# A change to a kernel

A Trainium2 kernel in raw Bass. Each change is traced through the code before it is run; then its result is given, and at the end why.

## The inputs

From the reference program:

~~~python
D_MODEL = 1024
BATCH = 1
SEQ = 256
DEPTH = 2
HEAD_DIM = 64
N_HEADS = D_MODEL // HEAD_DIM
SB_HEADS = N_HEADS // 4
DIL_HEADS = N_HEADS - SB_HEADS
DIL_PATTERNS = ((128, 1), (512, 4), (2048, 16))
DIL_GROUP_HEADS = DIL_HEADS // len(DIL_PATTERNS)
OUT_WIDTH = (SB_HEADS + DIL_GROUP_HEADS) * HEAD_DIM
BLOCK = 128
N_BUCKETS = 32
MAX_DISTANCE = 2048
D_FF = 2816
RWKV_HEAD = 64
RWKV_HEADS = D_MODEL // RWKV_HEAD
D_DECAY_LORA = 64
D_AAA_LORA = 64
D_GATE_LORA = 160
NORM_EPS = 1e-6
GN_EPS = 64e-5
NEG_INF = -1e30
N_EVEN = (DEPTH + 1) // 2
N_ODD = DEPTH // 2
D_PLE = 256
D_POOL = 512
D_CONV = D_MODEL - D_POOL
POOL_WINDOWS = (2, 4, 8, 16)
N_POOL_GROUPS = len(POOL_WINDOWS)
POOL_GROUP_DIM = D_POOL // N_POOL_GROUPS
CONV_WIDTH = 31
D_IN_PROJ = D_POOL + 2 * D_CONV
D_FF_DENSE = 2816
N_EXPERTS = 8
TOP_K = 2
D_FF_EXPERT = 3584
N_DENSE = (DEPTH + 1) // 2
N_MOE = DEPTH // 2
DEEPNORM_ALPHA = (2.0 * DEPTH) ** 0.25
DEEPNORM_BETA = (8.0 * DEPTH) ** -0.25
def setup_inputs(seed=0):
    out = dict(first_inputs(seed))
    for name, value in second_inputs(seed + 1).items():
        if name != "x":
            out[name + "_2"] = value
    return out
def setup_inputs(seed=0):
    import zlib
    import numpy as np
    out = dict(_drawn_inputs(seed))
    spreads = {}
    factors = {'attn_q_norm': 7.901,
     'attn_k_norm': 7.716,
     'rw_w1': 8.0,
     'rw_w2': 8.0,
     'rw_a2': 2.903,
     'rw_kk': 80.579,
     'rw_lnx_b': 8.0,
     'pool_scale_2': 23.347,
     'conv_b_2': 6.582,
     'conv_ln_g_2': 27.573,
     'conv_ln_b_2': 29.994}
    for name, (base, spread) in spreads.items():
        noise = np.random.default_rng([zlib.crc32(name.encode()), seed]).standard_normal(out[name].shape)
        drawn = base * np.exp(spread * noise) if base else spread * noise
        out[name] = __import__('jax').numpy.asarray(drawn.astype(out[name].dtype))
    for name, factor in factors.items():
        out[name] = (out[name] * factor).astype(out[name].dtype)
    return out
~~~

## The kernel

This version passes the check below. Parts that the changes do not touch are left out, as marked.

~~~python
from contextlib import ExitStack
import numpy as np
import concourse.bass as bass
from concourse import mybir
F32 = mybir.dt.float32
F32R = mybir.dt.float32r
ALU = mybir.AluOpType
ACT = mybir.ActivationFunctionType
AX_X = mybir.AxisListType.X
P = 128
D = 1024
T = 256
KT = D // P
TT = T // P
# ... lines 15 to 19 left out
HEAD = 64
# ... lines 21 to 29 left out
RW_CHUNK = 64
# ... lines 31 to 70 left out
        at = CONST_AT[name]
# ... lines 72 to 83 left out
    before = (row < col).astype(np.float32)
# ... lines 85 to 148 left out
    def step(self, name):
        self.count += 1
        if self.counted:
            assert self.value[name] == self.count, (name, self.value[name], self.count)
        else:
            assert name not in self.value, name
            self.value[name] = self.count
        return self.semaphore, 1
    def at(self, name):
        return self.semaphore, self.value[name] if self.counted else 1
# ... lines 159 to 200 left out
        self.bank = [ctx.enter_context(nc.psum_tensor(f"bank{i}", [P, 512], F32)) for i in range(8)]
# ... lines 202 to 210 left out
        self.src_hi, self.src = track("source_hi_ready"), track("source_ready")
# ... lines 212 to 245 left out
        self.slot, self.landing, self.before = [], [], []
# ... lines 247 to 265 left out
        at = CONST_AT[name]
# ... lines 267 to 272 left out
        at = slice((j % HALVES) * HALF, (j % HALVES + 1) * HALF)
        return self.w_hi[:, at], self.w_lo[:, at]
    def taken(self, name, i, part=1):
# ... lines 276 to 278 left out
def raw_half(k, j):
    n, part = k.halves[j]
# ... lines 281 to 284 left out
        before = [j for j, (m, _) in enumerate(k.halves) if m < n]
# ... lines 286 to 291 left out
def split_hi(k, name, i, part=None):
    for j in ahead(k, name, i, part, k.hi_done):
# ... lines 294 to 297 left out
        k.act.copy(k.weights(j)[0], raw_half(k, j)).then_inc(k.w_hi_ready, 1)
        k.hi_done = j + 1
def split_lo(k, name, i, part=None):
# ... lines 301 to 308 left out
def mm(k, dst, lhsT, rhs, start, stop, shared=False):
    return k.pe.matmul(dst, lhsT, rhs, start=start, stop=stop, skip_group_check=shared)
def mm3(k, dst, w, at, src, src_at, start, stop, shared, moving_weights=False):
    for i, (a, b) in enumerate(((0, 0), (0, 1), (1, 0))):
        lhsT, rhs = (src[b][:, src_at], w[a][:, at]) if moving_weights else (w[a][:, at], src[b][:, src_at])
        ins = mm(k, dst, lhsT, rhs, start and i == 0, stop and i == 2, shared)
    return ins
def source_hi(k, fill, i, piece, width=T, src_hi=None):
    src_hi = src_hi or k.src_hi
    k.act.copy(blk(k.source[0], i, width), piece).then_inc(*src_hi.step((fill, i)))
def source_lo(k, fill, i, piece, width=T, src_hi=None, src=None):
    src_hi, src = src_hi or k.src_hi, src or k.src
    k.dve.wait_ge(*src_hi.at((fill, i)))
    k.dve.tensor_tensor(blk(k.source[1], i, width), piece, blk(k.source[0], i, width).bitcast(F32),
                        ALU.subtract).then_inc(*src.step((fill, i)))
# ... lines 324 to 330 left out
        ins = mm(k, k.bank[bank][:, 0:T], k.con("ones"), blk(k.sq, i), i == 0, i == n_k - 1)
# ... lines 332 to 348 left out
        ins = mm(k, k.bank[bank][:, 0:T], k.con("ones"), blk(z, i), i == 0, i == n_k - 1)
# ... lines 350 to 385 left out
def ffn_tensor(k, f, tr, names, first, n, late=False):
    gate_name, up_name, down_name = names
    src = k.all_src if f == "all" else k.src
    for i in range(n):
        banks = [k.bank[4 + 2 * (i % 2)], k.bank[5 + 2 * (i % 2)]]
        for part, name in ((0, gate_name), (1, up_name)):
            for s in range(2):
# ... lines 393 to 395 left out
                for b in range(2):
# ... lines 397 to 400 left out
                    for k4 in range(KT // 2):
                        kt = s * KT // 2 + k4
                        if i == 0 and part == 0 and b == 0:
                            k.pe.wait_ge(*src.at((f, kt)))
# ... lines 405 to 428 left out
def ffn_scalar(k, f, tr, names, first, n, late=False, scaled=False):
    product = "product" if late or scaled else "bank"
    gate_name, up_name, down_name = names
    for i in range(n):
# ... lines 433 to 436 left out
        for b in range(2):
            j = 2 * (i % 2) + b
            piece = blk(k.act_buf, j)
            if late:
                k.act.wait_ge(*tr.hidden.at((f, i, b, "gate")))
                k.act.activation(piece, piece, ACT.Silu).then_inc(*tr.gates.step((f, i, b, "silu")))
            else:
# ... lines 444 to 446 left out
                k.act.activation(piece, k.bank[4 + j][:, 0:T], ACT.Silu).then_inc(*tr.gates.step((f, i, b, "silu")))
# ... lines 448 to 450 left out
            k.act.copy(blk(k.hidden[0], j), piece).then_inc(*tr.gates.step((f, i, b, "hi")))
# ... lines 452 to 454 left out
def ffn_vector(k, f, tr, names, first, n, late=False, scale=None):
    gate_name, up_name, down_name = names
    for i in range(n):
# ... lines 458 to 461 left out
        for b in range(2):
            j = 2 * (i % 2) + b
            piece, bank = blk(k.act_buf, j), k.bank[4 + j]
# ... lines 465 to 490 left out
def residual_vector(k, f, tr, names, first, n, scale):
    for c in range(KT):
        if c % 2 == 0:
            k.dve.wait_ge(*down_done(k, f, tr, names, first, n, c))
        k.dve.scalar_tensor_tensor(blk(k.x, c), k.bank[c // 2][:, (c % 2) * T:(c % 2 + 1) * T], scale, blk(k.x, c),
                                   ALU.mult, ALU.add).then_inc(*k.x_added.step((f, c)))
def deep_residual_vector(k, f, tr, names, first, n, z):
    for c in range(KT):
        if c % 2 == 0:
            k.dve.wait_ge(*down_done(k, f, tr, names, first, n, c))
        k.dve.scalar_tensor_tensor(blk(z, c), blk(k.x, c), ALPHA, k.bank[c // 2][:, (c % 2) * T:(c % 2 + 1) * T],
                                   ALU.mult, ALU.add).then_inc(*tr.hidden.step((f, "z", c)))
# ... lines 503 to 506 left out
EXPERT_UNITS = D_FF_EXPERT // CHUNK
# ... lines 508 to 523 left out
def half_ffn_vector(k, which):
    f = f"half{which}"
    for i in range(KT):
        k.dve.wait_ge(*k.src_hi.at((f, i)))
        k.dve.scalar_tensor_tensor(blk(k.source[1], i), blk(k.x, i), k.col("ffn_norm", which * KT + i),
                                   blk(k.source[0], i).bitcast(F32), ALU.mult, ALU.subtract)\
            .then_inc(*k.src.step((f, i)))
    ffn_vector(k, f, k.ffn, FFN_NAMES, which * FFN_UNITS, FFN_UNITS, True)
    residual_vector(k, f, k.ffn, FFN_NAMES, which * FFN_UNITS, FFN_UNITS, 0.5)
def project_tensor(k, name, i, bank, fill=None, tokens_first=False):
    for s in range(2):
        jh = k.half[name, i, s]
        k.pe.wait_ge(k.w_ready, jh + 1)
        for j in range(2):
            for k4 in range(KT // 2):
                kt = s * KT // 2 + k4
                if fill is not None and j == 0:
                    k.pe.wait_ge(*k.src.at((fill, kt)))
# ... lines 542 to 562 left out
        at = 3 * A
# ... lines 564 to 580 left out
def attention_tensor(k):
# ... lines 582 to 628 left out
    for u in range(2):
        row_product_tensor(k, "attn_w_out", u, k.source, 2 * u,
                           lambda s: k.pe.wait_ge(*k.src.at(("merged", 2 * u + s))), u == 0, u == 1)
def stick_scores_tensor(k, a, h):
    rows, block, bank = slice(HEAD * (h % 2), HEAD * (h % 2) + HEAD), h // 2, k.bank[h]
# ... lines 634 to 638 left out
    bank, soft = k.bank[h], a.slot[h][:, N_LOGIT:2 * N_LOGIT]
# ... lines 640 to 644 left out
def stick_values_tensor(k, a, h):
    rows, bank, wt = slice(HEAD * (h % 2), HEAD * (h % 2) + HEAD), k.bank[h], a.slot[h][:, 3 * N_LOGIT:4 * N_LOGIT]
# ... lines 647 to 649 left out
    mm(k, bank[rows, P:T], a.V[:, D + h * HEAD:D + (h + 1) * HEAD], wt[:, T:N_LOGIT], False, True, True)\
        .then_inc(*k.at_mm.step(("stick_values", h)))
def dilated_logits_tensor(k, a, j, tt, slot):
    rows = slice(HEAD * (j % 2), HEAD * (j % 2) + HEAD)
# ... lines 654 to 657 left out
    elif slot == 0:
# ... lines 659 to 663 left out
        ins = mm(k, k.bank[2 * slot + g // per_bank][:, a0:a0 + n_keys],
                 a.Q[rows, block * T + tt * P:block * T + (tt + 1) * P], a.K[rows, block * T:block * T + n_keys], True, True)
# ... lines 666 to 669 left out
def attention_scalar(k):
# ... lines 671 to 676 left out
    for i in range(12):
        split_both(split_hi, k, "attn_w_in", i)
        k.act.wait_ge(*k.taken("attn_w_in", i))
        if i == 2 or i >= 9:
            block = 0 if i == 2 else i - 8
            for tt in range(TT):
                ins = k.act.copy(a.V[:, tt * D + block * T:tt * D + (block + 1) * T],
                                 k.bank[4 + i % 2][:, tt * T:(tt + 1) * T])
        else:
            ins = k.act.copy((a.Q, a.K)[i][:, 0:2 * T] if i < 2 else a.unit(i), k.bank[4 + i % 2][:, :])
# ... lines 687 to 704 left out
        if i == 4:
            for h in range(SB_HEADS):
                rows = slice(HEAD * (h % 2), HEAD * (h % 2) + HEAD)
                k.act.wait_ge(*k.at_mm.at(("stick_values", h)))
                k.act.copy(a.merged[rows, h // 2 * T:(h // 2 + 1) * T], k.bank[h][rows, 0:T])\
                    .then_inc(*k.at_act.step(("stick_values", h)))
        for u in NORM_AFTER.get(i, ()):
# ... lines 712 to 714 left out
            k.act.activation(a.norm_tiles(u)[0], k.bank[6 + u % 2][:, :], ACT.Sqrt, bias=k.con("eps_rms"),
                             scale=1.0 / HEAD).then_inc(*k.at_act.step(("root", u)))
    for j0 in (0, 2):
# ... lines 718 to 725 left out
        for slot, (j, tt) in enumerate(tasks):
            n = N_GROUPS * (tt + 1)
            pt = a.slot[slot][:, N_GROUPS * T:2 * N_GROUPS * T]
            for p0 in range(0, n, 4):
                m = min(4, n - p0)
                k.act.wait_ge(*k.at_mm.at(("turned", j, tt, p0 // 4)))
                k.act.copy(pt[:, p0 * P:(p0 + m) * P], k.bank[2 * slot + p0 // 4][:, 0:m * P])\
                    .then_inc(*k.at_act.step(("turned", j, tt, p0 // 4)))
        for slot, (j, tt) in enumerate(tasks):
            rows = slice(HEAD * (j % 2), HEAD * (j % 2) + HEAD)
            at = (2 + j // 2) * T + tt * P
            k.act.wait_ge(*k.at_mm.at(("values", j, tt)))
            k.act.copy(a.merged[rows, at:at + P], k.bank[2 * slot][rows, 0:P])\
# ... lines 739 to 744 left out
def attention_vector(k):
# ... lines 746 to 750 left out
    for i in range(12):
        split_both(split_lo, k, "attn_w_in", i)
        if i == 3:
            for h in range(SB_HEADS):
# ... lines 755 to 760 left out
                k.dve.tensor_tensor(soft, soft, absz, ALU.add).then_inc(*k.at_dve.step(("soft1", h)))
# ... lines 762 to 783 left out
    for j0 in (0, 2):
        tasks = [(j, tt) for j in (j0, j0 + 1) for tt in (1, 0)]
        for slot, (j, tt) in enumerate(tasks):
# ... lines 787 to 792 left out
            for i, a0 in enumerate(range(0, width, per_bank * n_keys)):
                n_c = min(per_bank * n_keys, width - a0)
                ins = k.dve.scalar_tensor_tensor(w4[:, a0:a0 + n_c], k.bank[2 * slot + i][:, 0:n_c], SCALE,
                                                 a.bias[:, off + a0:off + a0 + n_c], ALU.mult, ALU.add)
# ... lines 797 to 815 left out
    for c in range(KT):
        if c == 0:
            k.dve.wait_ge(*k.taken("attn_w_out", 1))
        k.dve.scalar_tensor_tensor(blk(k.x, c), k.bank[c // 2][:, (c % 2) * T:(c % 2 + 1) * T], 1.0, blk(k.x, c),
                                   ALU.mult, ALU.add).then_inc(*k.x_added.step(("attn", c)))
def attention_gpsimd(k):
# ... lines 822 to 827 left out
    for j in range(GROUP_HEADS):
        ins = k.pool.tensor_tensor(a.bias[:, j * w3:(j + 1) * w3], a.bias[:, j * w3:(j + 1) * w3], a.dmask, ALU.add)
# ... lines 830 to 835 left out
class RwkvTiles:
    def __init__(self, k):
# ... lines 838 to 842 left out
        self.states = k.arena[:, 9 * A:9 * A + PAIRS * 4 * HEAD]
        at = 9 * A + 4 * T
        self.WC = k.arena[:, at:at + KT * T // RW_CHUNK]
        self.VN = k.arena[:, 10 * A:11 * A]
# ... lines 847 to 853 left out
        self.ar = k.arena[:, 0:2 * A].rearrange("p (w x) -> p w x", w=2)
# ... lines 855 to 858 left out
def rwkv_project_tensor(k, name, u, q, which, src):
# ... lines 860 to 864 left out
    bank = k.bank[4 + q % 4]
    for j in range(2):
        for kt in range(KT):
            if j == 0 and u == 0:
                k.pe.wait_ge(*k.rw_dve.at((which, kt)))
            ins = mm(k, bank[:, j * T:(j + 1) * T], w[:, kt * CHUNK + j * P:kt * CHUNK + (j + 1) * P], blk(src, kt),
                     kt == 0, kt == KT - 1)
    ins.then_inc(*k.raw_taken.step((name, u)))
def head_sums_tensor(k, u, src, ready, done):
    ready()
    for j in range(2):
        ins = mm(k, k.bank[u][:, j * T:(j + 1) * T], k.con("head_ones"), blk(src, 2 * u + j), True, True)
# ... lines 877 to 881 left out
def turn_values_tensor(k, t, u, q):
    k.pe.wait_ge(*k.rw_act.at(q - 4))
    k.pe.wait_ge(*k.rw_act.at(values_at("project", u)))
    for j in range(2):
        for s in range(TT):
            ins = k.pe.transpose(k.bank[4 + q % 4][:, (2 * j + s) * P:(2 * j + s + 1) * P],
                                 blk(t.v, 2 * u + j)[:, s * P:(s + 1) * P], k.con("ident"))
    ins.then_inc(*k.rw_mm.step(("values", u)))
def rwkv_tensor(k):
# ... lines 891 to 894 left out
    w_in, w_out = k.raw_unit("lora_in", 0, P, 2 * KT * HEAD), k.raw_unit("lora_out", 0, HEAD, 2 * D)
    k.pe.wait_ge(*k.landed(k.unit["lora_in", 0]))
    for i, which in enumerate((1, 4)):
        for kt in range(KT):
            k.pe.wait_ge(*k.rw_dve.at((which, kt)))
            ins = mm(k, k.bank[4 + q % 4][0:HEAD, 0:T], w_in[:, (i * KT + kt) * HEAD:(i * KT + kt + 1) * HEAD],
# ... lines 901 to 904 left out
    for i in range(2):
        k.pe.wait_ge(*k.rw_act.at(i))
        for c in range(0, KT, 2):
            if q >= 4:
                k.pe.wait_ge(*k.rw_act.at(q - 4))
            for j in range(2):
                ins = mm(k, k.bank[4 + q % 4][:, j * T:(j + 1) * T],
                         w_out[:, i * D + (c + j) * P:i * D + (c + j + 1) * P], t.lora[0:HEAD, i * T:(i + 1) * T],
# ... lines 913 to 950 left out
    for kt in range(0, KT, PAIRS):
# ... lines 952 to 963 left out
def rwkv_scalar(k):
# ... lines 965 to 969 left out
    for i, func in enumerate((ACT.Tanh, ACT.Copy)):
        k.act.wait_ge(*(k.rw_mm.at("lora") if i == 0 else k.raw_taken.at(("lora_in", 0))))
        k.act.activation(t.lora[0:HEAD, i * T:(i + 1) * T], k.bank[4 + q % 4][0:HEAD, 0:T], func)\
            .then_inc(*k.rw_act.step(q))
        q += 1
    for i, (dst, offset) in enumerate(((t.ld, "rw_w0"), (t.a, "rw_a0"))):
        for c in range(0, KT, 2):
            k.act.wait_ge(*(k.raw_taken.at(("lora_out", 0)) if i == 1 and c == KT - 2 else k.rw_mm.at(("out", q))))
            for j in range(2):
                ins = k.act.activation(blk(dst, c + j), k.bank[4 + q % 4][:, j * T:(j + 1) * T], ACT.Sigmoid,
# ... lines 980 to 983 left out
    for u in range(4):
        k.act.wait_ge(*k.raw_taken.at(("rw_wk", u)))
        k.act.copy(unit_of(t.kx, u), k.bank[4 + q % 4][:, :]).then_inc(*k.rw_act.step(q))
# ... lines 987 to 998 left out
    for u in range(4):
        k.act.wait_ge(*k.raw_taken.at(("rw_wr", u)))
        k.act.copy(unit_of(t.r, u), k.bank[4 + q % 4][:, :]).then_inc(*k.rw_act.step(q))
# ... lines 1002 to 1005 left out
    for c in range(0, KT, 2):
        k.act.wait_ge(*(k.raw_taken.at(("gate_out", 0)) if c == KT - 2 else k.rw_mm.at(("out", q))))
        k.act.copy(t.g[:, c * T:(c + 2) * T], k.bank[4 + q % 4][:, :]).then_inc(*k.rw_act.step(q))
        q += 1
    for what, u in VALUES:
        k.act.wait_ge(*(k.raw_taken.at(("rw_wv", u)) if what == "project" else k.rw_mm.at(("values", u))))
        k.act.copy(unit_of(t.v if what == "project" else t.VN, u), k.bank[4 + q % 4][:, :]).then_inc(*k.rw_act.step(q))
        q += 1
    k.act.wait_ge(*k.rw_act.at(q - 1))
    for kt in range(0, KT, PAIRS):
# ... lines 1016 to 1020 left out
def rwkv_vector(k):
# ... lines 1022 to 1030 left out
    def mixed(which, i):
        for kt in range(KT):
            dve.scalar_tensor_tensor(blk(t.xm[i], kt), blk(t.xx, kt), k.col("rw_mix", which * KT + kt),
                                     blk(k.xn, kt), ALU.mult, ALU.add).then_inc(*k.rw_dve.step((which, kt)))
# ... lines 1035 to 1040 left out
    for u in range(4):
        dve.wait_ge(*k.rw_act.at(2 + u))
        for c in (2 * u, 2 * u + 1):
            ins = dve.tensor_tensor_scan(blk(t.cum, c), k.con("restart"), blk(t.ld, c), 0.0, ALU.mult, ALU.add)
# ... lines 1045 to 1049 left out
    for u in range(4):
# ... lines 1051 to 1054 left out
        for c in (2 * u, 2 * u + 1):
            ins = dve.tensor_scalar(blk(t.tmp, c), blk(t.a, c), -1.0, k.col("rw_ka", c), ALU.add, ALU.mult)
        ins.then_inc(*ve.step(("ka", u)))
        dve.wait_ge(*ve.at(("ka", u)))
        dve.scalar_tensor_tensor(unit_of(t.kx, u), unit_of(t.tmp, u), 1.0, unit_of(t.kx, u), ALU.add, ALU.mult)\
# ... lines 1060 to 1094 left out
    for kt in range(0, KT, PAIRS):
        together(*(pair_vector(k, t, kt + i, i) for i in range(PAIRS)))
    for u in range(4):
        split_lo(k, "rw_wo", u)
        k.dve.wait_ge(*k.raw_taken.at(("rw_wo", u)))
        for j in range(2):
            c = 2 * u + j
            k.dve.tensor_tensor(blk(k.x, c), blk(k.x, c), k.bank[4 + u][:, j * T:(j + 1) * T], ALU.add)\
# ... lines 1103 to 1112 left out
    for kt in range(0, KT, PAIRS):
# ... lines 1114 to 1118 left out
N_MAT = 2 * TT
C = RW_CHUNK
QUADRANTS = ((0, 0), (1, 1), (0, 1), (1, 0))
def half_columns(z, size, which):
    return z.rearrange("p (q w b) -> p q w b", w=2, b=size)[:, :, which, :]
def dense(z, size):
    return z.rearrange("p (q b) -> p q b", b=size)
def part(i):
    return slice(i * HEAD, (i + 1) * HEAD)
class PairTiles:
    def __init__(self, k, t, kt, slot):
        first, second = t.homes[slot]
        self.sc_cols = first[:, 0:4 * N_MAT * C]
        self.sc = self.sc_cols.rearrange("p (m i w t) -> p m i w t", i=2, m=N_MAT, w=2)
        self.MabT, self.MrbT = self.sc[:, :, 0, 0, :], self.sc[:, :, 0, 1, :]
        self.MakT, self.MrkT = self.sc[:, :, 1, 0, :], self.sc[:, :, 1, 1, :]
        at = 4 * N_MAT * C
        self.Ti, self.TiT, self.U = (first[:, at + i * N_MAT * C:at + (i + 1) * N_MAT * C] for i in range(3))
        self.lev = [second[:, i * N_MAT * C:(i + 1) * N_MAT * C] for i in range(2)]
        self.KH, self.BH, self.Xs, self.y, self.y2 = (second[:, (2 + i) * T:(3 + i) * T] for i in range(5))
        self.VN = blk(t.VN, kt)
        x_home = (k.xn, k.sq)[slot // 2]
        self.X = [x_home[:, (slot % 2 * 4 + i) * N_MAT * C:(slot % 2 * 4 + i + 1) * N_MAT * C] for i in range(4)]
        self.X.append(k.hidden_scratch[:, slot * N_MAT * C:(slot + 1) * N_MAT * C])
        self.S = [t.states[:, (slot * 4 + i) * HEAD:(slot * 4 + i + 1) * HEAD] for i in range(4)]
        self.b = k.bank[2 * slot], k.bank[2 * slot + 1]
        self.bt, self.kt_ = blk(t.a, kt), blk(t.kx, kt)
        self.WC = t.WC[:, kt * 4:(kt + 1) * 4]
        self.ar = t.ar[:, :, kt * T:(kt + 1) * T]
        self.masks, self.kt = t.masks, kt
    def mask(self, i, n=1):
        return self.masks[:, i * C:(i + n) * C].rearrange("p (o t) -> p o t", o=1).to_broadcast([P, N_MAT, n * C])
def chunk_columns(s, c):
    return slice(s * P + c * C, s * P + (c + 1) * C)
def mat(z, c, m):
    return z[part(c), m * C:(m + 1) * C]
def mats(z):
    return z.rearrange("p (m t) -> p m t", m=N_MAT)
def pair_tensor(k, t, kt, slot):
    z = PairTiles(k, t, kt, slot)
    pe, p, a, d, g = k.pe, k.pair_mm[slot], k.pair_act[slot], k.pair_dve[slot], k.pair_pool[slot]
    b0, b1 = z.b
    head_ones, ident = k.con("head_ones"), k.con("ident")
    if kt >= PAIRS:
        pe.wait_ge(*a.at((kt - PAIRS, "std")))
    for s in range(TT):
        for i, src in enumerate((z.bt, z.kt_)):
            for h, c in QUADRANTS:
                at = (2 * s + i) * P
                mm(k, z.b[h][part(c), at:at + P].rearrange("p (w t) -> p w t", w=2), src[part(h), chunk_columns(s, c)],
                   z.ar[part(h), :, chunk_columns(s, c)], True, True)\
                    .then_inc(*p.step((kt, "sc", s, i, h, c)))
    yield
    for s in range(TT):
# ... lines 1173 to 1228 stand in the diff
            pe.wait_ge(*d.at((kt, "Xs", n)))
# ... lines 1230 to 1236 stand in the diff
            for i in range(4):
                for h in range(2):
                    ins = mm(k, b0[part(h), i * C:(i + 1) * C], z.S[i][part(h), :],
                             z.ar[part(h), 1, chunk_columns(i // 2, i % 2)], True, True)
            ins.then_inc(*p.step((kt, "y_states")))
        yield
        pe.wait_ge(*a.at((kt, "U", n)))
        if n < 3:
            for h in range(2):
                m = 2 * s + h
                mm(k, b0[part(h), 0:HEAD], mat(z.KH, c, m), mat(z.VN, c, m), True, False)
                ins = mm(k, b0[part(h), 0:HEAD], mat(z.BH, c, m), mat(z.U, c, m), False, True)
            ins.then_inc(*p.step((kt, "S", n + 1)))
            yield
    pe.wait_ge(*a.at((kt, "y")))
    for s in range(TT):
        for c, h in QUADRANTS:
            m = 2 * s + h
            mm(k, z.b[c][part(h), s * C:(s + 1) * C], mat(z.U, c, m), z.MrbT[part(c), 2 * h + s, :], True, False)
            ins = mm(k, z.b[c][part(h), s * C:(s + 1) * C], mat(z.VN, c, m), z.MrkT[part(c), 2 * h + s, :], False, True)
    ins.then_inc(*p.step((kt, "y")))
    yield
    pe.wait_ge(*d.at((kt, "y")))
    mm(k, b0[:, 0:T], head_ones, z.y, True, True).then_inc(*p.step((kt, "sum")))
    yield
    pe.wait_ge(*a.at((kt, "y2")))
    mm(k, b1[:, 0:T], head_ones, z.y2, True, True).then_inc(*p.step((kt, "sum2")))
    yield
def pair_scalar(k, t, kt, slot):
    z = PairTiles(k, t, kt, slot)
    act, p, a, d = k.act, k.pair_mm[slot], k.pair_act[slot], k.pair_dve[slot]
    b0, b1 = z.b
    yield
    yield
    if kt < PAIRS:
        act.wait_ge(*k.rw_zeroed.at("zeros"))
# ... lines 1273 to 1283 stand in the diff
        if n > 0:
            yield
        act.wait_ge(*p.at((kt, "U", n)))
        act.copy(z.U[part(c), s * P:(s + 1) * P], b1[part(c), 0:P]).then_inc(*a.step((kt, "U", n)))
        yield
        if n == 0:
            act.wait_ge(*p.at((kt, "S", 1)))
            act.copy(z.S[1], b0[:, 0:HEAD]).then_inc(*a.step((kt, "S", 1)))
        if n == 3:
            act.wait_ge(*p.at((kt, "y_states")))
            act.copy(z.y, b0[:, 0:T]).then_inc(*a.step((kt, "y")))
        yield
    yield
    act.wait_ge(*d.at((kt, "centred")))
    act.activation(z.y2, z.y, ACT.Square).then_inc(*a.step((kt, "y2")))
    yield
    act.wait_ge(*p.at((kt, "sum2")))
    act.activation(z.y2, b1[:, 0:T], ACT.Sqrt, bias=k.con("eps_gn"), scale=1.0 / HEAD).then_inc(*a.step((kt, "std")))
    yield
def pair_vector(k, t, kt, slot):
    z = PairTiles(k, t, kt, slot)
    dve, p, a, d, g = k.dve, k.pair_mm[slot], k.pair_act[slot], k.pair_dve[slot], k.pair_pool[slot]
    b0, b1 = z.b
    def chained(ins, name):
        ins.then_inc(*d.step((kt, name)))
        dve.wait_ge(*d.at((kt, name)))
    for h in range(2):
        half = 2 * N_MAT * C
        dve.wait_ge(*p.at((kt, "sc", 1, 1, h, 1 - h)))
        dve.tensor_tensor(z.sc_cols[:, h * half:(h + 1) * half].rearrange("p (m x) -> p m x", m=N_MAT),
                          z.b[h][:, :].rearrange("p (m x) -> p m x", m=N_MAT), z.mask(0, 2), ALU.mult)\
            .then_inc(*d.step((kt, "sc", h)))
# ... lines 1316 to 1325 stand in the diff
        yield
# ... lines 1327 to 1338 stand in the diff
        s, c = divmod(n, 2)
        if n > 0:
            if n == 1:
# ... lines 1342 to 1349 stand in the diff
        if n in (1, 2):
            dve.wait_ge(*p.at((kt, "S", n + 1)))
            dve.wait_ge(*(a.at((kt, "S", 1)) if n == 1 else d.at((kt, "S", n))))
            dve.scalar_tensor_tensor(z.S[n + 1], z.S[n], z.WC[:, n:n + 1], b0[:, 0:HEAD], ALU.mult, ALU.add)\
                .then_inc(*d.step((kt, "S", n + 1)))
        yield
    dve.wait_ge(*p.at((kt, "y")))
    dve.wait_ge(*a.at((kt, "y")))
    for c in range(2):
        piece = z.y.rearrange("p (s c t) -> p s c t", s=TT, c=2)[:, :, c, :]
        ins = dve.tensor_tensor(piece, z.b[c][:, 0:P].rearrange("p (s t) -> p s t", s=TT), piece, ALU.add)
    ins.then_inc(*d.step((kt, "y")))
    yield
    dve.wait_ge(*p.at((kt, "sum")))
    chained(dve.scalar_tensor_tensor(z.y, b0[:, 0:T], -1.0 / HEAD, z.y, ALU.mult, ALU.add), "centred")
    yield
    dve.wait_ge(*a.at((kt, "std")))
    chained(dve.reciprocal(z.y2, z.y2), "rstd")
    chained(dve.scalar_tensor_tensor(z.y, z.y, k.col("rw_lnx_g", kt), z.y2, ALU.mult, ALU.mult), "y_scaled")
    chained(dve.scalar_tensor_tensor(z.y, z.y, k.col("rw_lnx_b", kt), blk(t.bonus, kt), ALU.add, ALU.add), "y_bonus")
    dve.tensor_tensor(blk(t.r, kt), z.y, blk(t.g, kt), ALU.mult).then_inc(*d.step((kt, "out")))
def pair_gpsimd(k, t, kt, slot):
    z = PairTiles(k, t, kt, slot)
    pool, p, d, g = k.pool, k.pair_mm[slot], k.pair_dve[slot], k.pair_pool[slot]
    def level(li):
        pool.tensor_tensor(mats(z.lev[li % 2]), z.MabT, z.mask(3 + li), ALU.mult).then_inc(*g.step((kt, "level", li)))
    def hat(src, name):
        src3 = src.rearrange("p (c t) -> p c t", t=C)
        wc = z.WC.rearrange("p (c o) -> p c o", o=1).to_broadcast([P, T // C, C])
# ... lines 1379 to 1388 stand in the diff
    hat(z.bt, "BH")
    yield
    hat(z.kt_, "KH")
    for li in range(len(LEVELS) - 2):
        pool.wait_ge(*p.at((kt, "x", li)))
        level(li + 2)
        yield
TE_TAPS = 13
VP, UP = T + PAD_CONV, T + PAD_POOL
def tap_matrix(k, i):
    at = ARENA - 4 * TE_TAPS * P
    return k.arena[:, at + i * P:at + (i + 1) * P]
def taps_gpsimd(k, layer):
    for i in range(4 * TE_TAPS):
        g, j = i // TE_TAPS, i % TE_TAPS
        ins = k.pool.tensor_scalar(tap_matrix(k, i), k.con("ident"), k.col("conv_w_2", (layer * CONV_WIDTH + j) * 4 + g),
                                   None, ALU.mult)
    ins.then_inc(*k.mix_pool.step((layer, "taps")))
class MixerTiles:
    def __init__(self, k):
        at = 0
        for name, n in (("up", 4 * UP), ("s_a", 4 * UP), ("s_b", 4 * UP), ("vp", 4 * VP), ("val", 4 * T), ("y", 4 * T),
                        ("cat", KT * T), ("inv", 4 * T), ("dd", 4 * T), ("z", KT * T), ("gate", 4 * T)):
            tile = k.arena[:, at:at + n]
            at += n
            if name in ("up", "s_a", "s_b", "vp", "inv", "dd"):
                tile = tile.rearrange("p (g t) -> p g t", g=4)
            if name == "up":
                self.up = tile
            elif name == "s_a":
                self.s_a = tile
            elif name == "s_b":
                self.s_b = tile
            elif name == "vp":
                self.vp = tile
            elif name == "val":
                self.val = tile
            elif name == "y":
                self.y = tile
            elif name == "cat":
                self.cat = tile
            elif name == "inv":
                self.inv = tile
            elif name == "dd":
                self.dd = tile
            elif name == "z":
# ... lines 1435 to 1439 left out
def mixer_tensor(k, layer):
# ... lines 1441 to 1465 left out
    for i in range(4):
        if i == 0:
            k.pe.wait_ge(*k.src.at((("pool", layer), 3)))
        k.pe.wait_ge(*k.mix_dve.at((layer, "y", i)))
        ins = mm(k, k.bank[4][:, 0:T], k.con("ones"), blk(t.y, i), i == 0, i == 3)
    ins.then_inc(*k.norm_sums.step((f, "mean")))
    squares_tensor(k, f, 5, 4)
    for half in range(2):
        j = k.half["conv_pw_2", layer, half]
        k.pe.wait_ge(k.w_ready, j + 1)
        for c in range(4):
            for k2 in range(2):
                kt = 2 * half + k2
                if c == 0:
                    k.pe.wait_ge(*k.src.at((f, kt)))
# ... lines 1481 to 1484 left out
    for u in range(4):
        if u >= 2:
            k.pe.wait_ge(*k.src.at((("point", layer), u - 2)))
        else:
            k.pe.wait_ge(*k.norm_roots.at((f, "std")))
        for s in range(2):
            jh = k.half["w_out_2", 4 * layer + u, s]
            k.pe.wait_ge(k.w_ready, jh + 1)
            if u == 0 and s == 1:
                k.pe.wait_ge(*k.src.at((("point", layer), 1)))
# ... lines 1495 to 1501 left out
def mixer_scalar(k, layer):
# ... lines 1503 to 1507 left out
    for q, u in enumerate(IN_ORDER):
        split_both(split_hi, k, "w_in_2", 6 * layer + u)
        bank = k.bank[4 + q % 4]
        k.act.wait_ge(*k.taken("w_in_2", 6 * layer + u))
        if q < 2:
            ins = k.act.copy(t.val[:, 2 * q * T:(2 * q + 2) * T], bank[:, :])
        elif q < 4:
            ins = k.act.activation(t.gate[:, 2 * (q - 2) * T:(2 * (q - 2) + 2) * T], bank[:, :], ACT.Sigmoid)
        else:
            k.act.wait_ge(*k.mix_pool.at((layer, "zeroed")))
            ins = k.act.copy(t.up[:, 2 * (q - 4):2 * (q - 4) + 2, PAD_POOL:UP],
# ... lines 1519 to 1531 left out
    for g in range(4):
# ... lines 1533 to 1536 left out
        k.act.copy(blk(k.source[0], 4 + g), blk(t.y, g)).then_inc(*k.src_hi.step((f, g)))
    split_both(split_hi, k, "conv_pw_2", layer)
    k.act.wait_ge(*k.taken("conv_pw_2", layer))
    for u in range(2):
        k.act.copy(blk(k.source[0], 2 + u, 2 * T), k.bank[6 + u][:, :]).then_inc(*k.src_hi.step((("point", layer), u)))
# ... lines 1542 to 1544 left out
def mixer_vector(k, layer):
# ... lines 1546 to 1557 left out
    for g in range(4):
        y = blk(t.y, g)
        for j in range(TE_TAPS, CONV_WIDTH):
            w, tap = k.col("conv_w_2", (layer * CONV_WIDTH + j) * 4 + g), t.vp[:, g, j:j + T]
            if j == TE_TAPS:
                ins = k.dve.tensor_scalar(y, tap, w, k.col("conv_b_2", layer * 4 + g), ALU.mult, ALU.add)
            else:
                ins = k.dve.scalar_tensor_tensor(y, tap, w, y, ALU.mult, ALU.add)
# ... lines 1566 to 1568 left out
        k.dve.tensor_tensor(y, y, k.bank[6 + g // 2][:, (g % 2) * T:(g % 2 + 1) * T], ALU.add)\
# ... lines 1570 to 1579 left out
    for g in range(4):
        k.dve.wait_ge(*k.src_hi.at((f, g)))
        k.dve.tensor_tensor(blk(k.source[1], 4 + g), blk(t.y, g), blk(k.source[0], 4 + g).bitcast(F32), ALU.subtract)\
            .then_inc(*k.src.step((f, g)))
# ... lines 1584 to 1586 left out
    for u in range(4):
        split_both(split_lo, k, "w_out_2", 4 * layer + u)
        k.dve.wait_ge(*k.taken("w_out_2", 4 * layer + u))
        for j in range(2):
            c = 2 * u + j
            k.dve.scalar_tensor_tensor(blk(t.z, c), blk(k.x, c), ALPHA, k.bank[4 + u][:, j * T:(j + 1) * T], ALU.mult,
                                       ALU.add).then_inc(*k.mix_dve.step((layer, "z", c)))
    norm_to_x_vector(k, ("ln1", layer), t.z, "ln1_g_2", layer)
def source_lo_wide(k, fill, i, at, piece):
    k.dve.wait_ge(*k.src_hi.at((fill, i)))
    k.dve.tensor_tensor(blk(k.source[1], at, 2 * T), piece, blk(k.source[0], at, 2 * T).bitcast(F32), ALU.subtract)\
        .then_inc(*k.src.step((fill, i)))
def mixer_gpsimd(k, layer):
# ... lines 1600 to 1611 left out
    for i, w in enumerate(POOL_WINDOWS):
        dst = t.sums[i]
        k.pool.tensor_tensor(dst[:, i:4, PAD_POOL:UP], cur[:, i:4, PAD_POOL:UP],
                             cur[:, i:4, PAD_POOL - w // 2:UP - w // 2], ALU.add)\
            .then_inc(*k.mix_pool.step((layer, "sum", i)))
        k.pool.wait_ge(*k.mix_pool.at((layer, "sum", i)))
        cur = dst
    k.pool.wait_ge(k.inverse_landed, 16 * (layer + 1))
    for i in range(4):
        ins = k.pool.tensor_tensor(t.dd[:, i, :], t.sums[i][:, i, PAD_POOL:UP], t.inv[:, i, :], ALU.mult)
# ... lines 1622 to 1630 left out
def per_layer_tensor(k, layer):
    row_product_tensor(k, "ple_w_2", layer, k.hidden, 0, lambda s: k.pe.wait_ge(*k.src.at((("p", layer), s))), True, True)
    for u in range(4):
        project_tensor(k, "ple_gate_w_2", 4 * layer + u, 4 + u, ("ln2", layer) if u == 0 else None)
def per_layer_scalar(k, layer):
# ... lines 1636 to 1639 left out
    for i in range(2):
        k.act.copy(blk(k.hidden[0], i), blk(pT, i)).then_inc(*k.src_hi.step((("p", layer), i)))
# ... lines 1642 to 1647 left out
def per_layer_vector(k, layer):
    A = KT * T
    pT, gate, prod = k.arena[:, 0:2 * T], k.arena[:, A:2 * A], k.arena[:, 2 * A:3 * A]
    for i in range(2):
        k.dve.wait_ge(*k.src_hi.at((("p", layer), i)))
        k.dve.tensor_tensor(blk(k.hidden[1], i), blk(pT, i), blk(k.hidden[0], i).bitcast(F32), ALU.subtract)\
            .then_inc(*k.src.step((("p", layer), i)))
# ... lines 1655 to 1661 left out
    for c in range(KT):
        k.dve.tensor_tensor(blk(k.x, c), blk(k.x, c), blk(prod, c), ALU.add)\
            .then_inc(*k.x_added.step((("ple", layer), c)))
E = N_EXPERTS
# ... lines 1666 to 1672 left out
        self.earlier, self.ramp = k.arena[:, 6 * A:6 * A + P], k.arena[:, 6 * A + P:6 * A + 2 * P]
# ... lines 1674 to 1681 left out
def route_tensor(k):
    t = MoeTiles(k)
    at = PARAM_AT["router_w_2"]
    for tt in range(TT):
        for kt in range(KT):
# ... lines 1687 to 1692 left out
    ones, bank = k.con("ones"), k.bank[7]
# ... lines 1694 to 1701 left out
def route_scalar(k):
# ... lines 1703 to 1707 left out
    for tt in range(TT):
# ... lines 1709 to 1713 left out
def route_vector(k, tile_limit):
# ... lines 1715 to 1717 left out
    for tt in range(TT):
# ... lines 1719 to 1726 left out
        for n, m, hot in ((1, m1, o1), (2, m2, o2)):
            chained(k.dve.tensor_reduce(m, lg, AX_X, ALU.max), ("max", n))
            chained(k.dve.tensor_scalar(eq, lg, m, 1e9, ALU.is_lt, ALU.mult), ("below", n))
            chained(k.dve.tensor_tensor(eq, eq, iota, ALU.add), ("order", n))
            chained(k.dve.tensor_reduce(i1, eq, AX_X, ALU.min), ("first", n))
            chained(k.dve.tensor_scalar(hot, iota, i1, None, ALU.is_equal), ("hot", n))
            chained(k.dve.scalar_tensor_tensor(lg, hot, -3e38, lg, ALU.mult, ALU.add), ("rest", n))
        k.dve.tensor_tensor(dif, m2, m1, ALU.subtract).then_inc(*k.route_dve.step(("difference", tt)))
        k.dve.wait_ge(*k.route_act.at(tt))
        chained(k.dve.tensor_scalar(w1, w2, 1.0, None, ALU.add), "w1")
        chained(k.dve.reciprocal(w1, w1), "inverse")
        chained(k.dve.tensor_tensor(w2, w2, w1, ALU.mult), "w2")
        chained(k.dve.tensor_tensor(t.chosen[:, here], o1, o2, ALU.add), "chosen")
        chained(k.dve.tensor_scalar(o1, o1, w1, None, ALU.mult), "o1")
        chained(k.dve.scalar_tensor_tensor(t.gates[:, here], o2, w2, o1, ALU.mult, ALU.add), "gates")
# ... lines 1742 to 1760 left out
    before = k.hi_done, k.lo_done
# ... lines 1762 to 1769 left out
    after = k.hi_done, k.lo_done
# ... lines 1771 to 1774 left out
def all_tensor(k):
    t = MoeTiles(k)
    for tt in range(TT):
        ins = k.pe.transpose(k.bank[6][0:E, tt * P:(tt + 1) * P], t.gates[:, tt * E:(tt + 1) * E], k.con("ident"))
# ... lines 1779 to 1788 left out
def all_scalar(k):
    t = MoeTiles(k)
    k.act.wait_ge(*k.spread_mm.at("turned"))
    k.act.copy(t.gT, k.bank[6][0:E, 0:T]).then_inc(*k.spread_act.step("turned"))
    for e in range(0, E, 2):
        k.act.wait_ge(*k.spread_mm.at(e))
        k.act.copy(t.wide[:, e * T:(e + 2) * T], k.bank[4 + e // 2 % 2][:, :]).then_inc(*k.spread_act.step(e))
# ... lines 1796 to 1806 left out
def own_tensor(k):
    t = MoeTiles(k)
    mt, sc, ve = k.own_mm, k.own_act, k.own_dve
    ident = k.con("ident")
# ... lines 1811 to 1817 left out
    def gather(e):
# ... lines 1819 to 1822 left out
        for half in range(2):
            bank = spare_bank(ve.at(("gathered", e, half)))
            for k4 in range(4):
                for tt in range(TT):
# ... lines 1827 to 1830 left out
        bank = spare_bank(sc.at(("back", e)))
        for tt in range(TT):
            ins = k.pe.transpose(bank[:, tt * P:(tt + 1) * P], t.pick_g[q][:, tt * P:(tt + 1) * P], ident)
        ins.then_inc(*mt.step(("back", e)))
    def gate_or_up(n, part, name):
        e, i = divmod(n, EXPERT_UNITS)
        bank = k.bank[4 + n % 2]
        for s in range(2):
            j = k.half[name, n, s]
            k.pe.wait_ge(k.w_ready, j + 1)
            if i == 0 and part == 0:
                k.pe.wait_ge(*ve.at(("gathered", e, s)))
            for k4 in range(KT // 2):
                kt = s * KT // 2 + k4
                at = (e % 2) * KT * P + kt * P
                ins = mm3(k, bank[:, part * T:(part + 1) * T], k.weights(j), slice(k4 * CHUNK, (k4 + 1) * CHUNK),
                          k.source, slice(at, at + P), kt == 0, kt == KT - 1, False, True)
            ins.then_inc(k.w_read, 1)
    def turn(n):
        k.pe.wait_ge(*ve.at(("product", n)))
        bank = spare_bank(ve.at(("hidden", n)))
        for i in range(2):
            ins = k.pe.transpose(bank[:, i * P:(i + 1) * P], k.act_buf[:, n % 2 * T + i * P:n % 2 * T + (i + 1) * P], ident)
# ... lines 1854 to 1878 left out
    for tt in range(TT):
        for half in range(2):
            bank = spare_bank(sc.at(("x", tt, half)))
            for i in range(4):
                kt = 4 * half + i
                ins = k.pe.transpose(bank[:, i * P:(i + 1) * P], k.x[:, kt * T + tt * P:kt * T + (tt + 1) * P], ident)
            ins.then_inc(*mt.step(("x", tt, half)))
    gather(0)
    last = E * EXPERT_UNITS - 1
    for n in range(last + 1):
# ... lines 1889 to 1901 left out
    turn(last)
    down(last)
    scatter(E - 1)
def own_scalar(k):
# ... lines 1906 to 1908 left out
    def gather(e, spare):
# ... lines 1910 to 1919 left out
        k.act.copy(t.back[q], k.bank[6 + spare % 2][:, 0:T]).then_inc(*sc.step(("back", e)))
        return spare
    def turn(n, spare):
# ... lines 1923 to 1926 left out
        k.act.copy(blk(k.hidden[0], n % 2), k.bank[6 + spare % 2][:, 0:T]).then_inc(*sc.step(("hidden", n)))
# ... lines 1928 to 1945 left out
    last = E * EXPERT_UNITS - 1
# ... lines 1947 to 1964 left out
def own_vector(k):
# ... lines 1966 to 1992 left out
    def scatter(e, spare):
        for u in range(4):
            spare += 1
            piece = t.z[:, 2 * u * T:(2 * u + 2) * T]
            k.dve.wait_ge(*mt.at(("z", e, u)))
            k.dve.wait_ge(*(ve.at("z") if e == 0 else ve.at(("z", e - 1, u))))
            k.dve.tensor_tensor(piece, piece, k.bank[6 + spare % 2][:, :], ALU.add).then_inc(*ve.step(("z", e, u)))
# ... lines 2000 to 2004 left out
    last = E * EXPERT_UNITS - 1
    for n in range(last + 1):
# ... lines 2007 to 2011 left out
        piece = blk(k.act_buf, n % 2)
        k.dve.wait_ge(*sc.at(("silu", n)))
        k.dve.tensor_tensor(piece, piece, k.bank[4 + n % 2][:, T:2 * T], ALU.mult).then_inc(*ve.step(("product", n)))
# ... lines 2015 to 2025 left out
def tensor_program(k):
# ... lines 2027 to 2035 left out
    ffn_tensor(k, "dense", k.ffn, DENSE_NAMES, 0, FFN_UNITS)
    ln_to_x_tensor(k, ("ln2", 0), dense_z(k), lambda c: k.pe.wait_ge(*k.ffn.hidden.at(("dense", "z", c))))
# ... lines 2038 to 2053 left out
def scalar_program(k):
# ... lines 2055 to 2076 left out
    for q in range(2 * TT):
        k.act.wait_ge(*k.store_mm.at(q))
        k.act.copy(nat[:, q * 512:(q + 1) * 512], k.bank[4 + q][:, :]).then_inc(*k.store_act.step(q))
    k.act.wait_ge(*k.store_act.at(2 * TT - 1))
# ... lines 2081 to 2112 left out
def sync_program(k):
    for n, (name, i, _) in enumerate(k.stream):
# ... lines 2115 to 2124 left out
        src = k.dram[name][i]
        rows, cols = src.shape
        k.sp.dma_start(k.raw_slots[k.slot[n]][0:rows, 0:cols], src).then_inc(k.slot_landed[k.slot[n]], 16)
# ... lines 2128 to 2188 left out
def kernel(**inputs):
# ... lines 2190 to 2193 left out
    dram = {name: nc.dram_tensor(f"in_{name}", a.shape, mybir.dt.from_np(a.dtype), kind="ExternalInput").ap()
# ... lines 2195 to 2199 left out
~~~

## The check

Each version is built for the chip and then run in the instruction-level simulator with its race detector on. The run must end, and the outputs must be finite and agree with the reference within bounds. A version can fail by a data race, a semaphore race, a deadlock, NaN or inf, wrong values, a read of memory that it has not written, or a refusal by the build. The simulator fills memory that was never written with NaN and refuses most reads of bytes that still belong to an earlier tile.

## Change 1, to the kernel above

~~~diff
--- before.py
+++ after.py
@@ -1173,56 +1173,57 @@
         for h, c in QUADRANTS:
             if s == 0 and c == h:
                 pe.wait_ge(*d.at((kt, "sc", h)))
-            ins = mm(k, mat(z.b[h], c, s), z.ar[part(h), 0, chunk_columns(s, c)], z.bt[part(h), chunk_columns(s, c)],
-                     True, True)
+            mm(k, mat(z.b[h], c, s), z.ar[part(h), 0, chunk_columns(s, c)], z.bt[part(h), chunk_columns(s, c)],
+               True, True)
+    for s in range(TT):
+        for h, c in QUADRANTS:
+            ins = mm(k, mat(z.b[h], 1 - c, 2 + s), z.bt[part(h), chunk_columns(s, c)],
+                     z.ar[part(h), 0, chunk_columns(s, c)], True, True)
     ins.then_inc(*p.step((kt, "ab")))
     yield
     for li, size in enumerate(LEVELS):
         last = li == len(LEVELS) - 1
         pe.wait_ge(*d.at((kt, "t", li - 1)))
         pe.wait_ge(*g.at((kt, "level", li)))
-        if 0 < li < 4:
-            pe.wait_ge(*a.at((kt, ("Xs", "BH", "KH")[li - 1])))
         lev, X = z.lev[li % 2], z.X[li]
         for m in range(N_MAT):
             for c in range(2):
-                ins = mm(k, dense(b0[part(c), m * C // 2:(m + 1) * C // 2], size), mat(lev, c, m),
+                ins = mm(k, dense(b0[part(1 - c), m * C // 2:(m + 1) * C // 2], size), mat(lev, c, m),
                          half_columns(mat(z.Ti, c, m), size, 0), True, True)
         ins.then_inc(*p.step((kt, "x", li)))
+        if li == 1:
+            for m in range(N_MAT):
+                for c in range(2):
+                    ins = mm(k, mat(b1, 1 - c, m), z.MakT[part(c), m // 2 + m % 2 * 2, :], mat(z.VN, c, m), True, True)
+            ins.then_inc(*p.step((kt, "Xs")))
+        elif 1 < li < 4:
+            dst, src = (("BH", z.bt), ("KH", z.kt_))[li - 2]
+            pe.wait_ge(*g.at((kt, dst)))
+            for s in range(TT):
+                ins = pe.transpose(b1[:, s * P:(s + 1) * P], src[:, s * P:(s + 1) * P], ident)
+            ins.then_inc(*p.step((kt, dst)))
         yield
         pe.wait_ge(*a.at((kt, "X", li)))
         if li == 0:
-            pe.wait_ge(*g.at((kt, "TiT")))
+            pe.wait_ge(*d.at((kt, "TiT")))
+        elif li < 4:
+            pe.wait_ge(*a.at((kt, ("Xs", "BH", "KH")[li - 1])))
         for m in range(N_MAT):
             for c in range(2):
                 ins = mm(k, dense(b1[part(c), m * C // 2:(m + 1) * C // 2], size), mat(X, c, m),
                          half_columns(mat(z.TiT, c, m), size, 1), True, True)
-        if not last:
-            at = N_MAT * C // 2
-            for m in range(N_MAT):
+            if not last:
                 for c in range(2):
-                    ins = mm(k, dense(b1[part(c), at + m * C // 2:at + (m + 1) * C // 2], size), mat(z.TiT, c, m),
+                    ins = mm(k, dense(b0[part(1 - c), m * C // 2:(m + 1) * C // 2], size), mat(z.TiT, c, m),
                              half_columns(mat(X, c, m), size, 0), True, True)
         ins.then_inc(*p.step((kt, "t", li)))
-        if li == 0:
-            for m in range(N_MAT):
-                for c in range(2):
-                    ins = mm(k, mat(b0, c, m), z.MakT[part(c), m // 2 + m % 2 * 2, :], mat(z.VN, c, m),
-                             True, True)
-            ins.then_inc(*p.step((kt, "Xs")))
-        elif li < 3:
-            dst, src = (("BH", z.bt), ("KH", z.kt_))[li - 1]
-            pe.wait_ge(*g.at((kt, dst)))
-            for s in range(TT):
-                ins = pe.transpose(b0[:, s * P:(s + 1) * P], src[:, s * P:(s + 1) * P], ident)
-            ins.then_inc(*p.step((kt, dst)))
         yield
     for n in range(4):
         s, c = divmod(n, 2)
         if n > 0:
             pe.wait_ge(*(a.at((kt, "S", 1)) if n == 1 else d.at((kt, "S", n))))
             for h in range(2):
-                ins = mm(k, z.b[h][part(c), P:P + HEAD], z.ar[part(h), 0, chunk_columns(s, c)], z.S[n][part(h), :],
+                ins = mm(k, z.b[h][part(1 - c), P:P + HEAD], z.ar[part(h), 0, chunk_columns(s, c)], z.S[n][part(h), :],
                          True, True)
             ins.then_inc(*p.step((kt, "keys", n)))
             yield
@@ -1230,7 +1231,7 @@
         else:
             pe.wait_ge(*d.at((kt, "tt", len(LEVELS) - 1)))
         for h in range(2):
-            ins = mm(k, b1[part(c), h * HEAD:(h + 1) * HEAD], mat(z.TiT, c, 2 * h + s), mat(z.Xs, c, 2 * s + h),
+            ins = mm(k, b1[part(c), h * HEAD:(h + 1) * HEAD], mat(z.TiT, 1 - c, 2 * h + s), mat(z.Xs, 1 - c, 2 * s + h),
                      True, True)
         ins.then_inc(*p.step((kt, "U", n)))
         if n == 3:
@@ -1273,11 +1274,11 @@
     for li, size in enumerate(LEVELS):
         act.wait_ge(*p.at((kt, "x", li)))
         act.copy(half_columns(z.X[li], size, 0), dense(b0[:, 0:N_MAT * C // 2], size)).then_inc(*a.step((kt, "X", li)))
+        if 0 < li < 4:
+            name, dst = (("Xs", z.Xs), ("BH", z.BH), ("KH", z.KH))[li - 1]
+            act.wait_ge(*p.at((kt, name)))
+            act.copy(dst, b1[:, 0:T]).then_inc(*a.step((kt, name)))
         yield
-        if li < 3:
-            name, dst = (("Xs", z.Xs), ("BH", z.BH), ("KH", z.KH))[li]
-            act.wait_ge(*p.at((kt, name)))
-            act.copy(dst, b0[:, 0:T]).then_inc(*a.step((kt, name)))
         yield
     for n in range(4):
         s, c = divmod(n, 2)
@@ -1316,10 +1317,12 @@
     yield
     dve.wait_ge(*p.at((kt, "ab")))
     for h in range(2):
-        dve.tensor_tensor(mats(z.Ti)[:, 2 * h:2 * h + 2, :], z.b[h][:, 0:P].rearrange("p (m t) -> p m t", m=2),
-                          z.mask(8)[:, 0:2, :], ALU.mult).then_inc(*d.step((kt, "Ti0", h)))
-    dve.wait_ge(*d.at((kt, "Ti0", 1)))
+        for to, at, mask in ((z.Ti, 0, 8), (z.TiT, P, 2)):
+            dve.tensor_tensor(mats(to)[:, 2 * h:2 * h + 2, :], z.b[h][:, at:at + P].rearrange("p (m t) -> p m t", m=2),
+                              z.mask(mask)[:, 0:2, :], ALU.mult).then_inc(*d.step((kt, "T0", h, mask)))
+    dve.wait_ge(*d.at((kt, "T0", 1, 2)))
     dve.tensor_tensor(mats(z.Ti), mats(z.Ti), z.mask(9), ALU.add).then_inc(*d.step((kt, "t", -1)))
+    dve.tensor_tensor(mats(z.TiT), mats(z.TiT), z.mask(9), ALU.add).then_inc(*d.step((kt, "TiT")))
     yield
     for li, size in enumerate(LEVELS):
         last = li == len(LEVELS) - 1
@@ -1327,12 +1330,12 @@
         dve.wait_ge(*p.at((kt, "t", li)))
         dve.wait_ge(*(d.at((kt, "t", li - 1))))
         if li == 0:
-            dve.wait_ge(*g.at((kt, "TiT")))
+            dve.wait_ge(*d.at((kt, "TiT")))
         piece = half_columns(z.TiT, size, 1)
         dve.tensor_tensor(piece, piece, dense(b1[:, 0:N_MAT * C // 2], size), ALU.add).then_inc(*d.step((kt, "tt", li)))
         if not last:
             piece = half_columns(z.Ti, size, 0)
-            dve.tensor_tensor(piece, piece, dense(b1[:, N_MAT * C // 2:N_MAT * C], size), ALU.add)\
+            dve.tensor_tensor(piece, piece, dense(b0[:, 0:N_MAT * C // 2], size), ALU.add)\
                 .then_inc(*d.step((kt, "t", li)))
         yield
     for n in range(4):
@@ -1342,8 +1345,8 @@
                 dve.wait_ge(*a.at((kt, "Xs")))
             dve.wait_ge(*p.at((kt, "keys", n)))
             for h in range(2):
-                piece = mat(z.Xs, c, 2 * s + h)
-                ins = dve.tensor_tensor(piece, z.b[h][part(c), P:P + HEAD], piece, ALU.add)
+                piece = mat(z.Xs, 1 - c, 2 * s + h)
+                ins = dve.tensor_tensor(piece, z.b[h][part(1 - c), P:P + HEAD], piece, ALU.add)
             ins.then_inc(*d.step((kt, "Xs", n)))
             yield
         yield
@@ -1379,10 +1382,6 @@
         pool.tensor_tensor(src3, src3, wc, ALU.mult).then_inc(*g.step((kt, name)))
     pool.wait_ge(*d.at((kt, "sc", 1)))
     level(0)
-    yield
-    pool.tensor_tensor(mats(z.TiT), z.MabT, z.mask(2), ALU.mult).then_inc(*g.step((kt, "TiT0")))
-    pool.wait_ge(*g.at((kt, "TiT0")))
-    pool.tensor_tensor(mats(z.TiT), mats(z.TiT), z.mask(9), ALU.add).then_inc(*g.step((kt, "TiT")))
     yield
     level(1)
     pool.wait_ge(*p.at((kt, "ab")))
~~~

### Trace

1. Hunks in order.
 - pair_tensor "ab": keeps the Ti product at `mat(z.b[h], c, s)` and adds a transposed product at `mat(z.b[h], 1 - c, 2 + s)`; one `ab` increment follows both loops.
 - Level loop: x goes to `b0[part(1 - c)]`. Xs/BH/KH move from b0 (li 0..2) to b1 (li 1..3). The Ti update moves from b1 to `b0[part(1 - c)]`. The TiT wait changes from pool to vector, and the Xs/BH/KH wait moves to before "t".
 - keys and U: Xs, keys and TiT are addressed at `part(1 - c)`.
 - pair_scalar: the Xs/BH/KH copies now come from b1, before the first yield.
 - pair_vector: builds Ti and TiT from PSUM, reads the Ti update from b0, and adds keys at `1 - c`.
 - pair_gpsimd: loses the TiT build and one yield.

2. "ab" shapes and banks. C = 64 and N_MAT = 4. The second product fills columns (2+s)*64, so 128..255 of bank h, and over c = 0, 1 both partition halves. The vector read `z.b[h][:, at:at + P]` with at = P = 128 therefore meets only written columns. The bank held scores; `pe.wait_ge(*d.at((kt, "sc", h)))` fires at (0,0) and (1,1), the first touch of each bank, so the score read is over. Could two row tiles meet in one bank? Operands start at `part(h)` and the bank is `z.b[h]`, so each bank sees only row tile h. The Trainium skill's PSUM page makes different row tiles in one bank and quadrant the collision; that does not arise here.

3. Where does each chunk live? The first product is query by key, with chunk c on part(c): Ti. The second has lhsT bt and rhs ar, so key by query, the transpose, with chunk c on part(1-c): TiT. Its matrix index is 2h+s through `mats(to)[:, 2 * h:2 * h + 2, :]`, matching Ti and the score tile (columns `h*half`, m = 2h+s).

4. Level algebra, li = 0, m = 0, c = 0. x contracts lev and Ti on part(0) and writes part(1). ACT copies `z.X[0]` on equal partitions, so X of chunk 0 is on part(1). In "t" the index c now means partition: at c = 1, X and TiT both hold chunk 0. The TiT update lands at `b1[part(1)]`, where TiT of chunk 0 lives; the Ti update lands at `b0[part(0)]`, where Ti of chunk 0 lives. The case c = 1 mirrors it. Later levels repeat this, and the last skips the Ti update on both PE and DVE.

5. Is b0 free when "t" writes it? ACT read X from it, and `pe.wait_ge(*a.at((kt, "X", li)))` precedes. DVE then reads b0 after `p.at((kt, "t", li))`, and the next x waits `d.at((kt, "t", li - 1))`, whose increment is on the b0-reading instruction. For li = 0 that name is "t", -1, issued after DVE waited for `("T0", 1, 2)`; the count of the shared semaphore covers all four T0 reads of b0 and b1.

6. Is b1 free when Xs is written at li = 1? Its last reader is the "tt" 0 add. The PE waited only for "t" 0, but `step` gives each name the running count on one semaphore, and "tt" 0 increments one lower, so the value for "t" 0 needs both. At li = 2 the transposes also need ACT's Xs copy over: the PE waited `a.at((kt, "Xs"))` before "t" 1. BH and KH repeat that at li 2 and 3. At li = 4 no copy is outstanding. Mask indices 3+li end at 7 before mask 8, consistent with five levels and the five X tiles, so li 3 exists and is not last.

7. ACT reads X from b0 while the PE writes Xs into b1: different banks. ACT's copy from b1 ends before "t" writes b1. Within x, row tile c writes quadrants of part(1-c) only; within "t", row tile c writes part(c) of b1 and part(1-c) of b0. No bank and quadrant gets two row tiles in one phase, and phases on one bank are separated by the waits above.

8. Removed waits. The PE's `a.at(Xs...)` before x guarded b0; those results are now in b1. The pool's `g.at("TiT0")` ordered mult before add; DVE now waits `d.at((kt, "T0", 1, 2))` before both adds. That closes the read-after-write which the Trainium skill's VectorE page says needs a semaphore on one engine. First readers of TiT, PE at li 0 and DVE "tt" 0, wait `d.at((kt, "TiT"))`. No printed wait still names the pool's "TiT".

9. Masks. Previously TiT came from MabT, already causally masked, times mask 2; now mask 2 meets raw products. Does mask 2 remove acausal entries? The mask constants are left out. Ti already applies mask 8 to raw products, so a single mask on raw data is the pattern used for the other orientation. If mask 0 is plain 0/1 and mask 2 lies within it, the value is the same; no printed line contradicts this. The raw values are the transposes of those Ti already multiplies, so no new overflow enters.

10. Xs. At li = 1 chunk c with m = 2s+h goes to part(1-c) of b1 columns m*64, 256 in all, copied whole by `act.copy(dst, b1[:, 0:T])`. MakT index m//2 + m%2*2 = s + 2h is unchanged. U for n = 1 (s 0, c 1) contracts TiT(0, 2h) and Xs(0, h), both chunk 1, into `b1[part(1)]`, where ACT reads part(c). For n = 0 the PE has already waited for Xs at li 1, and n = 3 (c 1) runs the same way with s = 1.

11. keys, n = 1: output `z.b[h][part(0), 128:192]` from row tile h in bank h. DVE adds it to Xs on part(0), partitions equal, after `a.at((kt, "Xs"))`; U waits `d.at((kt, "Xs", n))`. Before keys, ACT's U 0 read of b1 is covered by `a.at((kt, "S", 1))`, a later count. The y_states writes of b0 at n = 3 follow the "Xs" 3 wait, so DVE's read is over.

12. Pool. level 1, then `p.at((kt, "ab"))`, then BH scaling bt in place. The "ab" increment sits on the last added matmul and the engine page has matmuls complete in program order, so every bt read is done. BH's transpose waits g at li 2, KH's at li 3. Level li+2 waits x li before reusing `lev[li % 2]`.

13. Deadlock? ACT now waits Xs in the phase of x 1; the PE issues x 1 and Xs in one phase without needing ACT between them. PE "t" 1 needs X 1 and Xs, both earlier in ACT's order. With slots interleaved, each PE phase of the levels depends only on earlier phases of other engines. The pool's shorter sequence only runs earlier. The body of `together` is left out, but no cycle follows from the printed order.

14. Slot reuse at kt ≥ 4. TiT is rewritten by DVE after this kt's "ab", which lies behind the previous kt's U reads in PE order. lev 1 is rewritten after d "sc" 1, itself behind this kt's scores. Neither overlaps an old reader.

15. Weighing. No certain fault was met. The riskiest new access is the b0 double use, x then the Ti update in one level; it is closed by `a.at((kt, "X", li))` and `d.at((kt, "t", li - 1))`. The remaining doubt is the unseen mask constants on raw products. The forecast is a pass.

Verdict before the run: it passes the check (chance of passing: 88 in 100).

### Result

The version passed the check. It also gave the right result on a Trainium2 chip.

## Why change 1 passed

A near version failed with a data race:

~~~text
PsumBankConflict: PSUM bank conflict (core 0): PE WRITE(bank0) and the earlier DVE READ(bank0) both use PSUM bank 0, partitions 64-95, and nothing orders them: the earlier instruction is DVE instruction #805 and engine PE is only synchronized with DVE instructions through #804.
Prior Instruction I-49423 : DVE TensorTensor out=[dt.float32@arena_set+15616:[[23296, 128], [1, 128]]] in=[dt.float32@bank0_set+128:[[512, 128], [1, 128]], dt.float32@arena_set+22784:[[23296, 128], [0, 2], [1, 64]]] op=AluOpType.mult  update:S[pair0_vector_done]++1
[cut]
~~~

From that version to this one:

~~~diff
--- before.py
+++ after.py
@@ -1318,12 +1318,9 @@
     dve.wait_ge(*p.at((kt, "ab")))
     for h in range(2):
-        dve.tensor_tensor(mats(z.Ti)[:, 2 * h:2 * h + 2, :], z.b[h][:, 0:P].rearrange("p (m t) -> p m t", m=2),
-                          z.mask(8)[:, 0:2, :], ALU.mult).then_inc(*d.step((kt, "Ti0", h)))
-    dve.wait_ge(*d.at((kt, "Ti0", 1)))
+        for to, at, mask in ((z.Ti, 0, 8), (z.TiT, P, 2)):
+            dve.tensor_tensor(mats(to)[:, 2 * h:2 * h + 2, :], z.b[h][:, at:at + P].rearrange("p (m t) -> p m t", m=2),
+                              z.mask(mask)[:, 0:2, :], ALU.mult).then_inc(*d.step((kt, "T0", h, mask)))
+    dve.wait_ge(*d.at((kt, "T0", 1, 2)))
     dve.tensor_tensor(mats(z.Ti), mats(z.Ti), z.mask(9), ALU.add).then_inc(*d.step((kt, "t", -1)))
-    for h in range(2):
-        dve.tensor_tensor(mats(z.TiT)[:, 2 * h:2 * h + 2, :], z.b[h][:, P:T].rearrange("p (m t) -> p m t", m=2),
-                          z.mask(2)[:, 0:2, :], ALU.mult).then_inc(*d.step((kt, "TiT0", h)))
-    dve.wait_ge(*d.at((kt, "TiT0", 1)))
     dve.tensor_tensor(mats(z.TiT), mats(z.TiT), z.mask(9), ALU.add).then_inc(*d.step((kt, "TiT")))
     yield
~~~

The easiest place to break is the first reuse of bank 0 after the new TiT build. The "ab" products now fill `z.b[h]` columns 128 to 255 with the TiT source, so DVE reads each bank twice, and at level 0 PE overwrites `b0[part(1 - c), ...]` and the only DVE increment it waits for there is `d.at((kt, "t", li - 1))`.

In this version all four reads, two per bank, are issued before `dve.wait_ge(*d.at((kt, "T0", 1, 2)))`; the add that increments "t", -1 follows that wait. PE's wait therefore covers every DVE read of b0 and b1.

The near version put the "t", -1 increment after the two Ti reads only, and read columns `P:T` for TiT afterwards. Its message shows that read, `bank0_set+128` with mult, as DVE instruction #805, while PE "is only synchronized with DVE instructions through #804". The PE write is not identified by instruction; the level 0 x product into b0 is the likely one, since it waits on "t", -1. The rule, from the message and the PSUM page, is that two engines on one bank and quadrant must be ordered even at different columns: x writes columns 0 to 127, the read takes 128 to 255.

The trace in hindsight. The forecast was right. Step 5 decided it: it says the increment "t", -1 is "issued after DVE waited for `("T0", 1, 2)`" and that the count covers "all four T0 reads of b0 and b1", which is exactly what the near version lacked. Step 8 used the same line for the read-after-write on DVE.



Step 9 rested on mask constants that are left out; the pass settles that masks 0, 2 and 8 give the right values on the raw products. Step 13 left the body of `together` open; the pass shows no deadlock. Step 15 named as riskiest the double use of b0 within one level, x then the Ti update; the near version failed on the same bank but at the reuse after the TiT build, which step 5 treats.

To carry over. When a change adds a second read of a PSUM bank, check that the semaphore value the next writer of that bank waits for is incremented after the new read too, even if the columns differ.
